# A change to a kernel

A Trainium2 kernel in Tile. Each change is traced through the code before it is run; then its result is given, and at the end why.

## The inputs

From the reference program:

~~~python
D_MODEL = 2048
BATCH = 1
SEQ = 256
DEPTH = 2
CHUNK = 64
EPS = 1e-6
D_POOL = D_MODEL // 2
POOL_WINDOWS = (2, 4, 8, 16)
N_POOL_GROUPS = len(POOL_WINDOWS)
POOL_GROUP = D_POOL // N_POOL_GROUPS
D_CONV = D_MODEL // 2
CONV_K = 31
D_AB_IN = D_POOL + 2 * D_CONV
D_SHORT = D_MODEL
SHORT_K = 3
D_FF = 4 * D_MODEL
N_EVEN = (DEPTH + 1) // 2
N_ODD = DEPTH // 2
kernel_name = "hybrid_pool_conformer_shortconv_trunk"
_drawn_inputs = setup_inputs
def setup_inputs(seed: int = 0) -> dict:
    key = jax.random.key(seed)
    ks = jax.random.split(key, 20)
    f32 = jnp.float32
    def nrm(k, shape, scale):
        return jax.random.normal(k, shape, f32) * scale
    def gain(k, shape):
        return 1.0 + 0.02 * jax.random.normal(k, shape, f32)
    return {
        "x": jax.random.normal(ks[0], (BATCH, SEQ, D_MODEL), f32),
        "mix_pre_g": gain(ks[1], (DEPTH, D_MODEL)),
        "mix_post_g": gain(ks[2], (DEPTH, D_MODEL)),
        "ffn_pre_g": gain(ks[3], (DEPTH, D_MODEL)),
        "ffn_post_g": gain(ks[4], (DEPTH, D_MODEL)),
        "ab_w_in": nrm(ks[5], (N_EVEN, D_MODEL, D_AB_IN), D_MODEL ** -0.5),
        "pool_w": nrm(ks[6], (N_EVEN, N_POOL_GROUPS, POOL_GROUP, POOL_GROUP), POOL_GROUP ** -0.5),
        "pool_scale": 1.0 + 0.1 * jax.random.normal(ks[7], (N_EVEN, D_POOL), f32),
        "conv_w": nrm(ks[8], (N_EVEN, CONV_K, D_CONV), CONV_K ** -0.5),
        "conv_b": nrm(ks[9], (N_EVEN, D_CONV), 0.02),
        "conv_ln_g": gain(ks[10], (N_EVEN, D_CONV)),
        "conv_ln_b": nrm(ks[11], (N_EVEN, D_CONV), 0.02),
        "ab_w_out": nrm(ks[12], (N_EVEN, D_POOL + D_CONV, D_MODEL), (D_POOL + D_CONV) ** -0.5),
        "sc_w_in": nrm(ks[13], (N_ODD, D_MODEL, 3 * D_SHORT), D_MODEL ** -0.5),
        "sc_conv_w": nrm(ks[14], (N_ODD, SHORT_K, D_SHORT), SHORT_K ** -0.5),
        "sc_w_out": nrm(ks[15], (N_ODD, D_SHORT, D_MODEL), D_SHORT ** -0.5),
        "ffn_w1": nrm(ks[16], (DEPTH, D_MODEL, D_FF), D_MODEL ** -0.5),
        "ffn_w2": nrm(ks[17], (DEPTH, D_FF, D_MODEL), D_FF ** -0.5),
    }
def setup_inputs(seed=0):
    import zlib
    import numpy as np
    out = dict(_drawn_inputs(seed))
    spreads = {}
    factors = {'ffn_pre_g': 2.874,
     'ffn_post_g': 3.341,
     'conv_ln_g': 14.47,
     'conv_ln_b': 14.358,
     'mix_post_g': 2.958,
     'pool_scale': 5.002}
    for name, (base, spread) in spreads.items():
        noise = np.random.default_rng([zlib.crc32(name.encode()), seed]).standard_normal(out[name].shape)
        drawn = base * np.exp(spread * noise) if base else spread * noise
        out[name] = __import__('jax').numpy.asarray(drawn.astype(out[name].dtype))
    for name, factor in factors.items():
        out[name] = (out[name] * factor).astype(out[name].dtype)
    return out
~~~

## The kernel

This version passes the check below.

~~~python
from contextlib import ExitStack
import numpy as np
import concourse.bass as bass
import concourse.tile as tile
from concourse import mybir
from concourse.masks import make_identity
from concourse._compat import with_exitstack
F32 = mybir.dt.float32
F32R = mybir.dt.float32r
BF16 = mybir.dt.bfloat16
AF = mybir.ActivationFunctionType
ALU = mybir.AluOpType
P = 128
D = 2048
T = 256
NT = T // P
KT = D // P
CB = 512
NCB = D // CB
DFF = 4 * D
DP = D // 2
PG = DP // 4
CONV_K = 31
HALO = CONV_K - 1
WINDOWS = (2, 4, 8, 16)
EPS = 1e-6
@with_exitstack
def trunk_kernel(
    ctx: ExitStack,
    tc: tile.TileContext,
    x, mix_pre_g, mix_post_g, ffn_pre_g, ffn_post_g, ab_w_in, pool_w, pool_scale,
    conv_w, conv_b, conv_ln_g, conv_ln_b, ab_w_out, sc_w_in, sc_conv_w, sc_w_out,
    ffn_w1, ffn_w2, pool_win, inv_cnt, out,
):
    nc = tc.nc
    pe, act, dve, pool = nc.tensor, nc.scalar, nc.vector, nc.gpsimd
    cst = ctx.enter_context(tc.tile_pool(name="cst", bufs=1))
    wp = ctx.enter_context(tc.tile_pool(name="wp", bufs=9))
    xp = ctx.enter_context(tc.tile_pool(name="xp", bufs=4))
    ap_ = ctx.enter_context(tc.tile_pool(name="ap", bufs=3))
    mp = ctx.enter_context(tc.tile_pool(name="mp", bufs=2))
    tp = ctx.enter_context(tc.tile_pool(name="tp", bufs=6))
    sp = ctx.enter_context(tc.tile_pool(name="sp", bufs=8))
    ps_g = ctx.enter_context(tc.tile_pool(name="ps_g", bufs=4, space=bass.MemoryType.PSUM))
    ps_t = ctx.enter_context(tc.tile_pool(name="ps_t", bufs=2, space=bass.MemoryType.PSUM))
    ps_c = ctx.enter_context(tc.tile_pool(name="ps_c", bufs=2, space=bass.MemoryType.PSUM))
    uid = [0]
    def nm(s):
        uid[0] += 1
        return f"{s}_{uid[0]}"
    def t512(shape=(P, CB), dt=F32):
        return tp.tile(list(shape), dt, tag="t512", name=nm("t"))
    def small(n=1):
        return sp.tile([P, n], F32, tag="sm", name=nm("sm"), padded_shape=[P, 4])
    def psg():
        return ps_g.tile([P, CB], F32, tag="g", name=nm("pg"))
    def pst():
        return ps_t.tile([P, CB], F32, tag="t", name=nm("pt"))
    xs = [cst.tile([P, D], F32, tag=f"x{t}", name=f"x{t}") for t in range(NT)]
    def load_x(t, c):
        cs = slice(c * CB, (c + 1) * CB)
        nc.sync.dma_start(xs[t][:, cs], x[t * P : (t + 1) * P, cs])
    ident = cst.tile([P, P], F32, tag="ident", name="ident")
    make_identity(nc, ident)
    ones = cst.tile([P, P], F32, tag="ones", name="ones")
    pool.memset(ones, 1.0 / DP)
    eps_t = cst.tile([P, 1], F32, tag="eps", name="eps_t")
    pool.memset(eps_t, EPS)
    par = cst.tile([P, 96 + 48 + 248], F32, tag="par", name="par")
    offs = {}
    def par_load(keyed, col, eng=pool):
        rows = t512()[:, :P]
        n = 0
        for key, v in keyed:
            offs.setdefault(key, col + n)
            eng.dma_start(rows[n : n + v.shape[0], :], v)
            n += v.shape[0]
        def tr():
            p = pst()
            pe.transpose(p[:, :n], rows[:n, :], ident[:n, :n])
            act.copy(par[:, col : col + n], p[:, :n])
        return tr
    def chan_rows(src):
        return src.rearrange("l (k p) -> (l k) p", p=P)
    def pcol(key, i):
        o = offs[key] + i
        return par[:, o : o + 1]
    specs = []
    def add_seg(w, k0, nk, c0):
        ids = []
        for k in range(k0, k0 + nk, 2):
            specs.append(
                (w[k * P : (k + 2) * P, c0 : c0 + CB].rearrange("(j p) n -> p j n", p=P), 2)
            )
            ids.append(len(specs) - 1)
        return ids
    seg = {}
    w0 = ab_w_in[0]
    for key, c0 in (("v0", DP), ("g0", 2 * DP), ("v1", DP + CB), ("g1", 2 * DP + CB),
                    ("u0", 0), ("u1", CB)):
        seg[key] = add_seg(w0, 0, KT, c0)
    seg["pw"] = []
    for h in range(2):
        specs.append((pool_w[0, 2 * h : 2 * h + 2].rearrange("g (c p) e -> p (g c) e", p=P), 4))
        seg["pw"].append(len(specs) - 1)
    for h in range(2):
        for cb in range(2):
            seg.setdefault(f"o{cb}a", []).extend(add_seg(ab_w_out[0], 4 * h, 4, cb * CB))
    for cb in (2, 3):
        seg[f"o{cb}a"] = add_seg(ab_w_out[0], 0, 8, cb * CB)
    for cb in (2, 3, 0, 1):
        seg[f"o{cb}b"] = add_seg(ab_w_out[0], 8, 8, cb * CB)
    NE = 8
    def add_ffn(l):
        for e in range(NE):
            for c in range(2):
                seg[f"f1_{l}_{e}_{c}"] = add_seg(ffn_w1[l], 0, KT, (2 * e + c) * CB)
            for cb in range(NCB):
                seg[f"f2_{l}_{e}_{cb}"] = add_seg(ffn_w2[l], 8 * e, 8, cb * CB)
    add_ffn(0)
    for j in range(4):
        for key, c0 in (("C", D), ("u", 2 * D), ("B", 0)):
            seg[f"s{key}{j}"] = add_seg(sc_w_in[0], 0, KT, c0 + j * CB)
    for cb in range(NCB):
        seg[f"so{cb}"] = add_seg(sc_w_out[0], 0, KT, cb * CB)
    add_ffn(1)
    pool_lo = set()
    for key in ("f1_0_0_0", "sC0", "f1_1_0_0"):
        pool_lo |= set(range(seg[key][0], seg[key][0] + 9))
    wt = {}
    nxt = [0]
    lo_eng = [lambda i: dve]
    def prep_to(i):
        while nxt[0] <= min(i, len(specs) - 1):
            src, nj = specs[nxt[0]]
            raw = wp.tile([P, 2 * CB], F32, tag="raw", name=nm("raw"), bufs=4)
            nc.sync.dma_start(raw.rearrange("p (j n) -> p j n", j=nj), src)
            hi = wp.tile([P, 2 * CB], F32R, tag="whi", name=nm("whi"))
            lo = wp.tile([P, 2 * CB], F32R, tag="wlo", name=nm("wlo"))
            act.copy(hi, raw)
            (pool if nxt[0] in pool_lo else lo_eng[0](nxt[0])).tensor_tensor(lo, raw, hi.bitcast(F32), ALU.subtract)
            wt[nxt[0]] = (hi, lo)
            nxt[0] += 1
    AHEAD = 8
    bg = []
    def run_bg(n=7):
        while bg and n > 0:
            bg.pop(0)()
            n -= 1
    tasks = []
    def later(d, fn):
        tasks.append([d, fn])
    def tick():
        run_bg()
        for task in tasks:
            task[0] -= 1
        while True:
            due = [task for task in tasks if task[0] <= 0]
            if not due:
                break
            tasks.remove(due[0])
            due[0][1]()
    def mms(ps, lhs, ids, k0, start, stop):
        prep_to(ids[-1])
        n = 2 * len(ids)
        for i, c in enumerate(ids):
            if i and i % 2 == 0:
                tick()
            hi, lo = wt[c]
            for j in range(2):
                k = 2 * i + j
                lh, ll = lhs(k0 + k)
                wh = hi[:, j * CB : (j + 1) * CB]
                wl = lo[:, j * CB : (j + 1) * CB]
                pe.matmul(ps, lh, wh, start=start and k == 0, stop=False)
                pe.matmul(ps, lh, wl, start=False, stop=False)
                pe.matmul(ps, ll, wh, start=False, stop=stop and k == n - 1)
        tick()
    def ahead(ids, t):
        n = len(ids)
        prep_to(ids[-1] + (AHEAD // 2 if t == 0 else AHEAD))
    def split_cols(p, col0, dst, scale_cols):
        hi, lo = dst
        for j in range(4):
            pj = p[:, j * P : (j + 1) * P]
            act.activation(hi[:, col0 + j, :], pj, AF.Copy, scale=scale_cols[j])
        for j in range(4):
            pj = p[:, j * P : (j + 1) * P]
            dve.scalar_tensor_tensor(
                lo[:, col0 + j, :], pj, scale_cols[j], hi[:, col0 + j, :].bitcast(F32),
                ALU.mult, ALU.subtract,
            )
    def split_plain(src, hi, lo):
        act.copy(hi, src)
        dve.tensor_tensor(lo, src, hi.bitcast(F32), ALU.subtract)
    def transpose4(src, p):
        for j in range(4):
            pe.transpose(p[:, j * P : (j + 1) * P], src[:, j * P : (j + 1) * P], ident)
    xT = {}
    def new_xT(t):
        for h in range(2):
            xT[t, h] = (
                xp.tile([P, 8, P], F32R, tag="xh", name=nm("xh")),
                xp.tile([P, 8, P], F32R, tag="xl", name=nm("xl")),
            )
    def lhs_x(t):
        def f(k):
            hi, lo = xT[t, k // 8]
            return hi[:, k % 8, :], lo[:, k % 8, :]
        return f
    def norm_chunk(t, c, gkey, gbase):
        p = pst()
        transpose4(xs[t][:, c * CB : (c + 1) * CB], p)
        split_cols(p, 4 * (c % 2), xT[t, c // 2], [pcol(gkey, gbase + 4 * c + j) for j in range(4)])
    def sumsq(parts):
        s = small()
        dve.tensor_reduce(s, parts, mybir.AxisListType.X, ALU.add)
        return s
    def row_ssq(t):
        parts = small(4)
        for c in range(4):
            junk = tp.tile([P, CB], BF16, tag="junk", name=nm("junk"), bufs=2)
            act.activation(junk, xs[t][:, c * CB : (c + 1) * CB], AF.Square,
                           accum_out=parts[:, c : c + 1])
        v = small()
        dve.tensor_scalar(v, sumsq(parts), 1.0 / D, EPS, ALU.mult, ALU.add)
        return v
    def rsqrt(v, y=None, root=None):
        s = small()
        if root:
            root(s)
        else:
            act.activation(s, v, AF.Sqrt)
        y = y or small()
        dve.reciprocal(y, s)
        h = small()
        dve.scalar_tensor_tensor(h, y, v, y, ALU.mult, ALU.mult)
        dve.tensor_scalar(h, h, -0.5, 1.5, ALU.mult, ALU.add)
        dve.tensor_tensor(y, y, h, ALU.mult)
        return y
    ms, rr, nparts = {}, {}, {}
    def row_scale(t):
        rr[t] = sp.tile([P, 1], F32, tag="rr", name=nm("rr"), bufs=4)
        rsqrt(row_ssq(t), rr[t])
    def post_gain(src, l, cb):
        g = mp.tile([P, CB], F32, tag="gp", name=nm("gp"))
        nc.sync.dma_start(g, src[l, cb * CB : (cb + 1) * CB].partition_broadcast(P))
        return g
    def close_row(t, s, nxt_gain, final=False):
        if not final:
            new_xT(t)
        for c in range(4):
            cs = slice(c * CB, (c + 1) * CB)
            if final and c == 0:
                for q in (slice(0, CB // 2), slice(CB // 2, CB)):
                    dve.scalar_tensor_tensor(xs[t][:, q], ms[t][:, q], s, xs[t][:, q],
                                             ALU.mult, ALU.add)
                    nc.sync.dma_start(out[t * P : (t + 1) * P, q], xs[t][:, q])
                continue
            dve.scalar_tensor_tensor(xs[t][:, cs], ms[t][:, cs], s, xs[t][:, cs], ALU.mult, ALU.add)
            if final:
                nc.sync.dma_start(out[t * P : (t + 1) * P, cs], xs[t][:, cs])
            else:
                later(2 + (c + 1) // 2, lambda c=c: norm_chunk(t, c, *nxt_gain))
    for t in range(NT):
        new_xT(t)
    first = par_load((("mix_pre", chan_rows(mix_pre_g)),), 0, act)
    ps_v = [psg(), psg()]
    def first_mm(t, i):
        lhs = lhs_x(t)
        hi, lo = wt[seg["v0"][i]]
        for k in (2 * i, 2 * i + 1):
            lh, ll = lhs(k)
            sl = slice((k % 2) * CB, (k % 2 + 1) * CB)
            pe.matmul(ps_v[t], lh, hi[:, sl], start=k == 0, stop=False)
            pe.matmul(ps_v[t], lh, lo[:, sl], start=False, stop=False)
            pe.matmul(ps_v[t], ll, hi[:, sl], start=False, stop=k == KT - 1)
    def first_norm(t, c):
        norm_chunk(t, c, "mix_pre", 0)
    first()
    for c in range(NCB):
        load_x(0, c)
        if c == 0:
            prep_to(0)
        load_x(1, c)
        first_norm(0, c)
        first_norm(1, c)
        for i in (2 * c, 2 * c + 1):
            prep_to(i)
            for t in range(NT):
                first_mm(t, i)
    rest = [
        par_load((("ffn_pre", chan_rows(ffn_pre_g)), ("conv_b", chan_rows(conv_b)),
                  ("ln_g", chan_rows(conv_ln_g)), ("ln_b", chan_rows(conv_ln_b)),
                  ("pool_scale", chan_rows(pool_scale))), 32),
        par_load((("scw", chan_rows(sc_conv_w[0])),), 96),
        par_load((("cw", chan_rows(conv_w[0])[:124]),), 144),
        par_load((("cw2", chan_rows(conv_w[0])[124:]),), 268),
    ]
    for t in range(NT):
        row_scale(t)
    for i, tr in enumerate(rest):
        later(1 + i, tr)
    pp = mp.tile([P, 8, HALO + T], F32, tag="m", name="pp")
    pool.memset(pp[:, :, :HALO], 0.0)
    cs_ = mp.tile([P, 8, T], F32, tag="m", name="cs_")
    def conv_half(h):
        accs = [ps_c.tile([P, 2, T], F32, tag="c", name=nm("acc")) for _ in range(2)]
        for k in range(CONV_K):
            for i in range(4):
                def op(k=k, i=i):
                    ct = 4 * h + i
                    a = accs[i // 2][:, i % 2, :]
                    src = pp[:, ct, k : k + T]
                    wcol = pcol("cw", k * 8 + ct)
                    if k == 0:
                        dve.tensor_scalar(a, src, wcol, pcol("conv_b", ct), ALU.mult, ALU.add)
                    else:
                        dve.scalar_tensor_tensor(a, src, wcol, a, ALU.mult, ALU.add)
                bg.append(op)
        for i in range(2):
            bg.append(lambda i=i: act.copy(cs_[:, 4 * h + 2 * i : 4 * h + 2 * i + 2, :], accs[i]))
    def gate_t(h, t, gl):
        p = pst()
        transpose4(gl, p)
        act.copy(
            pp[:, 4 * h : 4 * h + 4, HALO + t * P : HALO + (t + 1) * P],
            p.rearrange("p (c n) -> p c n", c=4),
        )
        if t == NT - 1:
            conv_half(h)
    uh, ul = {}, {}
    yT = {}
    pd_, pwin, icnt = {}, [], {}
    def load_pool():
        for s in range(2):
            raw = wp.tile([P, 2 * CB], F32, tag="raw", name=nm("rw"), bufs=4)
            nc.sync.dma_start(raw, pool_win[:, s * 1024 : (s + 1) * 1024])
            w = ap_.tile([P, 2 * CB], F32R, tag="ah" if s == 0 else "al", name=nm("pwin"))
            act.copy(w, raw)
            pwin.append(w)
    def pool_sum(g):
        ic = t512((P, T))
        nc.sync.dma_start(ic, inv_cnt[g * T : (g + 1) * T].partition_broadcast(P))
        p = pst()
        for c in range(2):
            ct = 2 * g + c
            o = p[:, c * T : (c + 1) * T]
            n = 0
            for s in range(2):
                for m in (uh[s], ul[s]):
                    pe.matmul(o, m[:, ct * P : (ct + 1) * P], pwin[s][:, g * T : (g + 1) * T],
                              start=n == 0, stop=n == 3)
                    n += 1
        pd = t512((P, 2, T))
        dve.tensor_tensor(
            pd, p.rearrange("p (c n) -> p c n", c=2),
            ic.unsqueeze(1).to_broadcast([P, 2, T]), ALU.mult,
        )
        ph = tp.tile([P, 2, T], F32R, tag="ph", name=nm("ph"), bufs=2)
        pl = tp.tile([P, 2, T], F32R, tag="pl", name=nm("pl"), bufs=2)
        split_plain(pd, ph, pl)
        pd_[g] = (ph, pl)
    def new_yT(i):
        yT[i] = (
            xp.tile([P, 4, T], F32R, tag="xh", name=nm("yh")),
            xp.tile([P, 4, T], F32R, tag="xl", name=nm("yl")),
        )
    def pool_mix(g):
        ph, pl = pd_[g]
        wh, wl = wt[seg["pw"][g // 2]]
        if g % 2 == 0:
            new_yT(g // 2)
        yh, yl = yT[g // 2]
        q = pst()
        for e in range(2):
            o = q[:, e * T : (e + 1) * T]
            n = 0
            for c in range(2):
                base = ((g % 2) * 2 + c) * 256 + e * P
                sh, sl_ = wh[:, base : base + P], wl[:, base : base + P]
                for a, b in ((sh, ph), (sl_, ph), (sh, pl)):
                    pe.matmul(o, a, b[:, c, :], start=n == 0, stop=n == 5)
                    n += 1
            kt = 2 * g + e
            sc = pcol("pool_scale", kt)
            act.activation(yh[:, kt % 4, :], o, AF.Copy, scale=sc)
            dve.scalar_tensor_tensor(yl[:, kt % 4, :], o, sc, yh[:, kt % 4, :].bitcast(F32),
                                     ALU.mult, ALU.subtract)
    vps = {}
    for t in range(NT):
        vps[t] = ps_v[t]
    for key in ("g0", "v1", "g1", "u0", "u1"):
        h = int(key[1])
        ids = seg[key]
        if key == "g0":
            lo_eng[0] = lambda i: pool
        if key == "u0":
            load_pool()
        for t in range(NT):
            ahead(ids, t)
            ps = psg()
            mms(ps, lhs_x(t), ids, 0, True, True)
            if key[0] == "v":
                vps[t] = ps
            elif key[0] == "g":
                sg = t512()
                act.activation(sg, ps, AF.Sigmoid, scale=rr[t])
                gl = t512()
                dve.scalar_tensor_tensor(gl, vps[t], rr[t], sg, ALU.mult, ALU.mult)
                later(1, lambda h=h, t=t, gl=gl: gate_t(h, t, gl))
            else:
                if h == 0:
                    uh[t] = ap_.tile([P, DP], F32R, tag="ah", name=nm("uh"))
                    ul[t] = ap_.tile([P, DP], F32R, tag="al", name=nm("ul"))
                sl = slice(h * CB, (h + 1) * CB)
                act.activation(uh[t][:, sl], ps, AF.Copy, scale=rr[t])
                dve.scalar_tensor_tensor(
                    ul[t][:, sl], ps, rr[t], uh[t][:, sl].bitcast(F32), ALU.mult, ALU.subtract
                )
        if key[0] == "u":
            prep_to(seg["pw"][-1])
            for i in range(2):
                later(1 + i, lambda g=2 * h + i: pool_sum(g))
                later(3 + i, lambda g=2 * h + i: pool_mix(g))
    def lhs_y(t):
        def f(k):
            hi, lo = yT[k // 4]
            return hi[:, k % 4, t * P : (t + 1) * P], lo[:, k % 4, t * P : (t + 1) * P]
        return f
    def ln_stats(t):
        xc = cs_[:, :, t * P : (t + 1) * P]
        mean = pst()[:, :P]
        for ct in range(8):
            pe.matmul(mean, ones, xc[:, ct, :], start=ct == 0, stop=ct == 7)
        dve.tensor_tensor(xc, xc, mean.unsqueeze(1).to_broadcast([P, 8, P]), ALU.subtract)
        sqs = []
        for h in range(2):
            sq = t512((P, 4, P))
            act.activation(sq, xc[:, 4 * h : 4 * h + 4, :], AF.Square)
            sqs.append(sq)
        later(1, lambda: ln_apply(t, xc, sqs))
    def ln_apply(t, xc, sqs):
        tsl = slice(t * P, (t + 1) * P)
        var = pst()[:, :P]
        for ct in range(8):
            pe.matmul(var, ones, sqs[ct // 4][:, ct % 4, :], start=ct == 0, stop=ct == 7)
        v = t512((P, P))
        dve.tensor_scalar(v, var, EPS, None, ALU.add)
        s = t512((P, P))
        act.activation(s, v, AF.Sqrt)
        y = t512((P, P))
        dve.reciprocal(y, s)
        dve.tensor_tensor(v, v, y, ALU.mult)
        dve.tensor_tensor(v, v, y, ALU.mult)
        dve.tensor_scalar(v, v, -0.5, 1.5, ALU.mult, ALU.add)
        dve.tensor_tensor(y, y, v, ALU.mult)
        dve.tensor_tensor(xc, xc, y.unsqueeze(1).to_broadcast([P, 8, P]), ALU.mult)
        for h in range(2):
            z = t512((P, 4, P))
            for i in range(4):
                ct = 4 * h + i
                dve.tensor_scalar(z[:, i, :], xc[:, ct, :], pcol("ln_g", ct), pcol("ln_b", ct),
                                  ALU.mult, ALU.add)
            sg = t512((P, 4, P))
            act.activation(sg, z, AF.Sigmoid)
            if t == NT - 1 and h == 1:
                warm = small()
                act.activation(warm, sg[:, 0, 0:1], AF.Sqrt)
            dve.tensor_tensor(z, z, sg, ALU.mult)
            hi, lo = yT[2 + h]
            split_plain(z, hi[:, :, tsl], lo[:, :, tsl])
    def mix_evac(t, cb, ps, gp, parts):
        junk = tp.tile([P, CB], BF16, tag="junk", name=nm("junk"), bufs=2)
        i = nparts[t] = nparts.get(t, -1) + 1
        act.activation(junk, ps, AF.Square, accum_out=parts[t][:, i % 4 : i % 4 + 1])
        dve.tensor_tensor(ms[t][:, cb * CB : (cb + 1) * CB], ps, gp, ALU.mult)
    def mix_close(t, parts, nxt_gain, final=False):
        base = small()
        dve.tensor_scalar(base, sumsq(parts[t][:, :3]), 1.0 / D, EPS, ALU.mult, ALU.add)
        last = parts[t][:, 3:4]
        v = small()
        dve.scalar_tensor_tensor(v, last, 1.0 / D, base, ALU.mult, ALU.add)
        r = rsqrt(v, root=lambda s: act.activation(s, last, AF.Sqrt, bias=base, scale=1.0 / D))
        close_row(t, r, nxt_gain, final)
    pss = {}
    for h in range(2):
        for cb in range(2):
            ids = seg[f"o{cb}a"][2 * h : 2 * h + 2]
            for t in range(NT):
                prep_to(ids[-1] + 4)
                if h == 0:
                    pss[cb, t] = psg()
                mms(pss[cb, t], lhs_y(t), ids, 4 * h, h == 0, h == 1)
    part = {}
    for t in range(NT):
        part[t] = ap_.tile([P, 2 * CB], F32, tag="ah", name=nm("opart"))
        for cb in range(2):
            act.copy(part[t][:, cb * CB : (cb + 1) * CB], pss[cb, t])
    for cb in (2, 3):
        ids = seg[f"o{cb}a"]
        for t in range(NT):
            prep_to(ids[-1] + 4)
            pss[cb, t] = psg()
            if (cb, t) == (2, 0):
                run_bg(10**6)
                for h in range(2):
                    new_yT(2 + h)
                for i in range(NT):
                    later(1 + i, lambda i=i: ln_stats(i))
            mms(pss[cb, t], lhs_y(t), ids, 0, True, False)
    parts = {t: sp.tile([P, 4], F32, tag="pt", name=nm("parts"), bufs=4) for t in range(NT)}
    lo_eng[0] = lambda i: dve
    for t in range(NT):
        ms[t] = mp.tile([P, D], F32, tag="m", name=nm("m"))
    gps = {}
    for cb, t in ((2, 0), (2, 1), (3, 0), (3, 1), (0, 0), (1, 0), (0, 1), (1, 1)):
        ids = seg[f"o{cb}b"]
        if cb not in gps:
            gps[cb] = post_gain(mix_post_g, 0, cb)
        ahead(ids, t)
        if cb >= 2:
            ps = pss[cb, t]
            mms(ps, lhs_y(t), ids, 8, False, True)
        else:
            ps = psg()
            mms(ps, lhs_y(t), ids, 8, True, True)
            o = part[t][:, cb * CB : (cb + 1) * CB]
            dve.tensor_tensor(o, ps, o, ALU.add)
            ps = o
        mix_evac(t, cb, ps, gps[cb], parts)
        if cb == 1:
            mix_close(t, parts, ("ffn_pre", 0))
    def ffn(l, nxt_gain, final=False):
        for t in range(NT):
            later(3 + t, lambda t=t: row_scale(t))
        parts = {t: sp.tile([P, 4], F32, tag="pt", name=nm("parts"), bufs=4) for t in range(NT)}
        for t in range(NT):
            ms[t] = mp.tile([P, D], F32, tag="m", name=nm("m"))
        for e in range(NE):
            aT = {t: (ap_.tile([P, 8, P], F32R, tag="ah", name=nm("ah")),
                      ap_.tile([P, 8, P], F32R, tag="al", name=nm("al"))) for t in range(NT)}
            for c in range(2):
                ids = seg[f"f1_{l}_{e}_{c}"]
                for t in range(NT):
                    ahead(ids, t)
                    ps = psg()
                    mms(ps, lhs_x(t), ids, 0, True, True)
                    rl = t512()
                    act.activation(rl, ps, AF.Relu, scale=rr[t])
                    a = t512()
                    act.activation(a, rl, AF.Square)
                    def tr(a=a, dst=aT[t], sl=slice(4 * c, 4 * c + 4)):
                        p = pst()
                        transpose4(a, p)
                        split_plain(p.rearrange("p (c n) -> p c n", c=4),
                                    dst[0][:, sl, :], dst[1][:, sl, :])
                    later(1, tr)
            def lhs_a(t):
                hi, lo = aT[t]
                return lambda k: (hi[:, k, :], lo[:, k, :])
            last = e == NE - 1
            order = [(cb, t) for cb in range(NCB) for t in range(NT)]
            if last:
                order = [(0, 0), (1, 0), (0, 1), (1, 1), (2, 0), (3, 0), (2, 1), (3, 1)]
            gps = {}
            for cb, t in order:
                ids = seg[f"f2_{l}_{e}_{cb}"]
                ahead(ids, t)
                ps = psg()
                mms(ps, lhs_a(t), ids, 0, True, True)
                dst = ms[t][:, cb * CB : (cb + 1) * CB]
                if e == 0:
                    act.copy(dst, ps)
                    continue
                dve.tensor_tensor(dst, ps, dst, ALU.add)
                if last:
                    if cb not in gps:
                        gps[cb] = post_gain(ffn_post_g, l, cb)
                    junk = tp.tile([P, CB], BF16, tag="junk", name=nm("junk"), bufs=2)
                    act.activation(junk, dst, AF.Square, accum_out=parts[t][:, cb : cb + 1])
                    eng = pool if final and (cb, t) == (NCB - 1, NT - 1) else dve
                    eng.tensor_tensor(dst, dst, gps[cb], ALU.mult)
                    if cb == NCB - 1:
                        mix_close(t, parts, nxt_gain, final)
    ffn(0, ("mix_pre", KT))
    for t in range(NT):
        later(3 + t, lambda t=t: row_scale(t))
    def sc_pad(j, t, pr, pad, cv):
        p = pst()
        transpose4(pr, p)
        act.copy(pad[:, :, 2 + t * P : 2 + (t + 1) * P], p.rearrange("p (c n) -> p c n", c=4))
        if t < NT - 1:
            return
        for k in range(3):
            for i in range(4):
                wcol = pcol("scw", k * 16 + 4 * j + i)
                if k == 0:
                    dve.tensor_scalar(cv[:, i, :], pad[:, i, :T], wcol, None, ALU.mult)
                else:
                    dve.scalar_tensor_tensor(cv[:, i, :], pad[:, i, k : k + T], wcol,
                                             cv[:, i, :], ALU.mult, ALU.add)
    def sc_gate(j, t, bs, cv):
        p = pst()
        transpose4(bs, p)
        tsl = slice(t * P, (t + 1) * P)
        yv = t512((P, 4, P))
        dve.tensor_tensor(yv, p.rearrange("p (c n) -> p c n", c=4), cv[:, :, tsl], ALU.mult)
        split_plain(yv, yT[j][0][:, :, tsl], yT[j][1][:, :, tsl])
    for j in range(4):
        cg = {}
        pj = mp.tile([P, 2, 4, 2 + T], F32, tag="m", name=nm("pj"))
        pad, cv = pj[:, 0], pj[:, 1, :, :T]
        pool.memset(pad[:, :, :2], 0.0)
        yT[j] = (
            (ap_ if j < 3 else xp).tile([P, 4, T], F32R, tag="ah" if j < 3 else "xh", name=nm("yh")),
            (ap_ if j < 3 else xp).tile([P, 4, T], F32R, tag="al" if j < 3 else "xl", name=nm("yl")),
        )
        for key in ("C", "u", "B"):
            ids = seg[f"s{key}{j}"]
            for t in range(NT):
                ahead(ids, t)
                ps = psg()
                mms(ps, lhs_x(t), ids, 0, True, True)
                if key == "C":
                    cg[t] = t512()
                    act.activation(cg[t], ps, AF.Copy, scale=rr[t])
                elif key == "u":
                    pr = t512()
                    dve.scalar_tensor_tensor(pr, ps, rr[t], cg[t], ALU.mult, ALU.mult)
                    later(1, lambda j=j, t=t, pr=pr, pad=pad, cv=cv: sc_pad(j, t, pr, pad, cv))
                else:
                    bs = t512()
                    act.activation(bs, ps, AF.Copy, scale=rr[t])
                    later(1, lambda j=j, t=t, bs=bs, cv=cv: sc_gate(j, t, bs, cv))
    parts = {t: sp.tile([P, 4], F32, tag="pt", name=nm("parts"), bufs=4) for t in range(NT)}
    for t in range(NT):
        ms[t] = mp.tile([P, D], F32, tag="m", name=nm("m"))
    for cb in range(NCB):
        ids = seg[f"so{cb}"]
        gp = post_gain(mix_post_g, 1, cb)
        for t in range(NT):
            ahead(ids, t)
            ps = psg()
            mms(ps, lhs_y(t), ids, 0, True, True)
            mix_evac(t, cb, ps, gp, parts)
            if cb == NCB - 1:
                mix_close(t, parts, ("ffn_pre", KT))
    ffn(1, None, final=True)
def _constants():
    win = np.zeros((P, 2, 4, T), np.float32)
    inv = np.zeros((4, T), np.float32)
    for g, w in enumerate(WINDOWS):
        for t in range(T):
            cnt = min(t + 1, w)
            inv[g, t] = np.float32(1.0) / np.float32(cnt)
            for s in range(t - cnt + 1, t + 1):
                win[s % P, s // P, g, t] += 1.0
            win[t % P, t // P, g, t] -= cnt
    return win.reshape(P, -1), inv.reshape(-1)
_INS = ["x", "mix_pre_g", "mix_post_g", "ffn_pre_g", "ffn_post_g", "ab_w_in", "pool_w",
        "pool_scale", "conv_w", "conv_b", "conv_ln_g", "conv_ln_b", "ab_w_out", "sc_w_in",
        "sc_conv_w", "sc_w_out", "ffn_w1", "ffn_w2"]
def kernel(**inputs):
    import concourse.bacc as _bacc
    from concourse.bass_utils import run_bass_kernel_spmd as _run
    nc = _bacc.Bacc("TRN2", target_bir_lowering=False, num_devices=1)
    arrays, args = {}, []
    for name in _INS:
        a = np.ascontiguousarray(inputs[name])
        if name == "x":
            a = a.reshape(T, D)
        arrays[f"in_{name}_dram"] = a
        args.append(nc.dram_tensor(f"in_{name}_dram", a.shape, mybir.dt.from_np(a.dtype),
                                   kind="ExternalInput").ap())
    for name, a in zip(("pool_win", "inv_cnt"), _constants()):
        arrays[f"in_{name}_dram"] = a
        args.append(nc.dram_tensor(f"in_{name}_dram", a.shape, mybir.dt.from_np(a.dtype),
                                   kind="ExternalInput").ap())
    args.append(nc.dram_tensor("out_0_dram", (T, D), F32, kind="ExternalOutput").ap())
    with tile.TileContext(nc, schedule_with_timeline_sim=True) as tc:
        trunk_kernel(tc, *args)
    r = _run(nc, [arrays], core_ids=[0])
    return r.results[0]["out_0_dram"].reshape(1, T, D)
~~~

## The check

Each version is built for the chip and then run in the instruction-level simulator with its race detector on. The run must end, and the outputs must be finite and agree with the reference within bounds. A version can fail by a data race, a semaphore race, a deadlock, NaN or inf, wrong values, a read of memory that it has not written, or a refusal by the build. The simulator fills memory that was never written with NaN and refuses most reads of bytes that still belong to an earlier tile. Tile gives a tile its slot at its first write; tiles of one tag take their slots in the order in which the code first writes them, while other ready work may be reordered; a deadlock over slots is found when the kernel is built. The race detector takes semaphore waits and drains, with what follows from them, as order. Queue order serves between TensorE's matmuls and transposes, except in the row-tile case below; on another engine it does not order a compute instruction's write after an earlier compute instruction's read, whatever the distance. It also counts as data races, when nothing orders them, two engines on one PSUM bank and 32-partition quadrant, reads included; two matmuls from different row tiles of one tiling mode into one bank and quadrant; and two Pool instructions in which different Q7 cores both read or both write the same 16 partitions, the cores being counted from each operand's start partition. A wait on an engine's compute instruction covers its earlier compute instructions. Most reads of SBUF or PSUM bytes last written under another tensor's name are refused, padding included.

## Change 1, to the kernel above

~~~diff
--- before.py
+++ after.py
@@ -124,10 +124,11 @@
     for cb in range(NCB):
         seg[f"so{cb}"] = add_seg(sc_w_out[0], 0, KT, cb * CB)
     add_ffn(1)
-    pool_lo = set()
+    pool_lo, lazy_lo = set(), set()
     for key in ("f1_0_0_0", "sC0", "f1_1_0_0"):
-        pool_lo |= set(range(seg[key][0], seg[key][0] + 9))
+        lazy_lo |= set(seg[key])
     wt = {}
+    pending = {}
     nxt = [0]
     lo_eng = [lambda i: dve]
     def prep_to(i):
@@ -138,8 +139,16 @@
             hi = wp.tile([P, 2 * CB], F32R, tag="whi", name=nm("whi"))
             lo = wp.tile([P, 2 * CB], F32R, tag="wlo", name=nm("wlo"))
             act.copy(hi, raw)
-            (pool if nxt[0] in pool_lo else lo_eng[0](nxt[0])).tensor_tensor(lo, raw, hi.bitcast(F32), ALU.subtract)
-            wt[nxt[0]] = (hi, lo)
+            i_, on_pool = nxt[0], nxt[0] in pool_lo
+            def low(raw=raw, hi=hi, lo=lo, on_pool=on_pool, eng=lo_eng[0](i_)):
+                for s in ((slice(0, CB), slice(CB, 2 * CB)) if on_pool else (slice(None),)):
+                    (pool if on_pool else eng).tensor_tensor(
+                        lo[:, s], raw[:, s], hi.bitcast(F32)[:, s], ALU.subtract)
+            if i_ in lazy_lo and not on_pool:
+                pending[i_] = low
+            else:
+                low()
+            wt[i_] = (hi, lo)
             nxt[0] += 1
     AHEAD = 8
     bg = []
@@ -175,6 +184,29 @@
                 pe.matmul(ps, lh, wh, start=start and k == 0, stop=False)
                 pe.matmul(ps, lh, wl, start=False, stop=False)
                 pe.matmul(ps, ll, wh, start=False, stop=stop and k == n - 1)
+        tick()
+    def mms_wide(ps, lhs, ids):
+        n = 2 * len(ids)
+        prep_to(ids[-1])
+        for i, c in enumerate(ids):
+            if i == n // 4:
+                tick()
+            for j in range(2):
+                k = 2 * i + j
+                wh = wt[c][0][:, j * CB : (j + 1) * CB]
+                lh, ll = lhs(k)
+                pe.matmul(ps, lh, wh, start=k == 0, stop=False)
+                pe.matmul(ps, ll, wh, start=False, stop=False)
+        tick()
+        for i, c in enumerate(ids):
+            if i == n // 4:
+                tick()
+            if c in pending:
+                pending.pop(c)()
+            for j in range(2):
+                k = 2 * i + j
+                pe.matmul(ps, lhs(k)[0], wt[c][1][:, j * CB : (j + 1) * CB],
+                          start=False, stop=k == n - 1)
         tick()
     def ahead(ids, t):
         n = len(ids)
@@ -234,9 +266,9 @@
         y = y or small()
         dve.reciprocal(y, s)
         h = small()
-        dve.scalar_tensor_tensor(h, y, v, y, ALU.mult, ALU.mult)
+        dve.tensor_scalar(h, y, v, y, ALU.mult, ALU.mult)
         dve.tensor_scalar(h, h, -0.5, 1.5, ALU.mult, ALU.add)
-        dve.tensor_tensor(y, y, h, ALU.mult)
+        dve.tensor_scalar(y, y, h, None, ALU.mult)
         return y
     ms, rr, nparts = {}, {}, {}
     def row_scale(t):
@@ -480,7 +512,7 @@
         dve.tensor_scalar(base, sumsq(parts[t][:, :3]), 1.0 / D, EPS, ALU.mult, ALU.add)
         last = parts[t][:, 3:4]
         v = small()
-        dve.scalar_tensor_tensor(v, last, 1.0 / D, base, ALU.mult, ALU.add)
+        dve.tensor_scalar(v, last, 1.0 / D, base, ALU.mult, ALU.add)
         r = rsqrt(v, root=lambda s: act.activation(s, last, AF.Sqrt, bias=base, scale=1.0 / D))
         close_row(t, r, nxt_gain, final)
     pss = {}
@@ -545,7 +577,10 @@
                 for t in range(NT):
                     ahead(ids, t)
                     ps = psg()
-                    mms(ps, lhs_x(t), ids, 0, True, True)
+                    if (e, c, t) == (0, 0, 0):
+                        mms_wide(ps, lhs_x(t), ids)
+                    else:
+                        mms(ps, lhs_x(t), ids, 0, True, True)
                     rl = t512()
                     act.activation(rl, ps, AF.Relu, scale=rr[t])
                     a = t512()
@@ -573,14 +608,13 @@
                 if e == 0:
                     act.copy(dst, ps)
                     continue
-                dve.tensor_tensor(dst, ps, dst, ALU.add)
+                dve.tensor_tensor(ps if last else dst, ps, dst, ALU.add)
                 if last:
                     if cb not in gps:
                         gps[cb] = post_gain(ffn_post_g, l, cb)
                     junk = tp.tile([P, CB], BF16, tag="junk", name=nm("junk"), bufs=2)
-                    act.activation(junk, dst, AF.Square, accum_out=parts[t][:, cb : cb + 1])
-                    eng = pool if final and (cb, t) == (NCB - 1, NT - 1) else dve
-                    eng.tensor_tensor(dst, dst, gps[cb], ALU.mult)
+                    act.activation(junk, ps, AF.Square, accum_out=parts[t][:, cb : cb + 1])
+                    dve.tensor_tensor(dst, ps, gps[cb], ALU.mult)
                     if cb == NCB - 1:
                         mix_close(t, parts, nxt_gain, final)
     ffn(0, ("mix_pre", KT))
@@ -621,7 +655,10 @@
             for t in range(NT):
                 ahead(ids, t)
                 ps = psg()
-                mms(ps, lhs_x(t), ids, 0, True, True)
+                if (j, key, t) == (0, "C", 0):
+                    mms_wide(ps, lhs_x(t), ids)
+                else:
+                    mms(ps, lhs_x(t), ids, 0, True, True)
                 if key == "C":
                     cg[t] = t512()
                     act.activation(cg[t], ps, AF.Copy, scale=rr[t])
~~~

### Trace

1. The hunks in order.
- H1: `pool_lo` becomes empty; `lazy_lo` holds the 8 spec ids of each of `f1_0_0_0`, `sC0`, `f1_1_0_0`.
- H2: in `prep_to`, the `lo` subtraction becomes the closure `low`, parked in `pending` for lazy ids. It touches tags `raw` (`bufs=4`), `whi` and `wlo` (pool `wp`, 9 slots each).
- H3: new `mms_wide`: first all `wh` matmuls of a segment, then per chunk the pending `low` and the `wl` matmuls, into one `psg()` bank.
- H4: `rsqrt` uses `tensor_scalar` with [P,1] pointer scalars.
- H5: `mix_close` uses `tensor_scalar` with an immediate and the pointer `base`.
- H6: `ffn` calls `mms_wide` at `(e, c, t) == (0, 0, 0)`.
- H7: on the last `e`, the sum is written into `ps` (PSUM); the Square and the gain read `ps`; the Pool variant goes.
- H8: the short-conv loop calls `mms_wide` at `(0, "C", 0)`.

2. H1 and H2, what each lazy chunk now holds. `add_seg(w, 0, KT, ...)` with KT = 16 and step 2 gives 8 chunks; call those of `f1_0_0_0` c0..c7. For each, `prep_to` emits `nc.sync.dma_start(raw..., src)` and `act.copy(hi, raw)`. `on_pool` is always false, so `pending[i_] = low`. In the passing code `raw` had its last reader in the same `prep_to` trip. Now its last reader is `low`, emitted only at `pending.pop(c)()` in the second loop of `mms_wide`. A `raw` slot is freed only after all readers of the tile.

3. When are the chunks prepared? Segment order ends `o2b, o3b, o0b, o1b`, each of 4 chunks, and `f1_0_0_0` follows `o1b` directly. In the loop over `(cb, t)`, `ahead` calls `prep_to(ids[-1] + (4 if t == 0 else 8))`.
- (3,1): o3b last + 8 = o1b last.
- (0,0): no new chunk.
- (1,0): o1b last + 4 = c3, so c0..c3 are loaded.
- (0,1): o0b last + 8 = c3 again.
- (1,1): o1b last + 8 = c7, so c4..c7 are loaded.
- `ffn(0)`, first trip: `ahead(ids, 0)` reaches c7 + 4, which is d0..d3 of `f1_0_0_1`; these are not lazy.

All of these are traced before `mms_wide`, so before any `low` of c0..c7.

4. The `raw` slots by hand, 4 in all.
- raw(c0)..raw(c3) take the four slots, once the o1b chunks release them.
- raw(c4) needs a free slot, so one of low(c0)..low(c3) must have run.

Question: is this already a cycle? `low(c0)` reads raw(c0) and hi(c0) and writes lo(c0). None of these depends on c4 as data. It is traced late, but ready work may be reordered, and on data alone the scheduler could run low(c0) early and free the slot. This point does not settle the matter; the `wlo` tag has to be checked.

5. The `wlo` first-write order. A tile receives its slot at its first write, and tiles of one tag are first written in the order the code writes them. The code writes the `wlo` tiles in this order:
- lo of the o1b chunks;
- lo(d0)..lo(d3), from `low()` called at once inside `ahead(ids, 0)` in `ffn`;
- lo(c0)..lo(c7), inside `mms_wide`.

So the first write of lo(c0) comes after the first writes of lo(d0)..lo(d3). `low(d0)` reads raw(d0), which has to be loaded first.

6. The `raw` first-write order is c0..c7, then d0..d3. raw(d0) therefore comes after raw(c4)..raw(c7). The chain:
- raw(c4) needs a slot held by c0..c3, freed only by `low(c0..c3)`;
- `low(c0)` first-writes lo(c0), ordered after lo(d3), and low(c1..c3) come later still;
- lo(d0) needs raw(d0), ordered after raw(c4).

The loop closes on itself. With four slots held by c0..c3, no reordering of ready work breaks it, since both orders are fixed by tag. This is a slot deadlock on every schedule, found when the kernel is built.

7. Does a tick release anything in between? `tick` runs `bg` and `tasks` only; neither holds `low`. The sole caller of `pending.pop` is `mms_wide`. `load_pool` uses `raw` much earlier and releases through `act.copy(w, raw)`. Nothing opens the cycle.

8. The `whi` tag, for a second look. It has 9 slots; c0..c7 take 8, d0 the ninth, and hi(d1) needs one of these nine released. For hi(c0), that needs low(c0) and the matmuls of t = 0 and t = 1 on c0. In the passing code lo(c0) was written early, so those matmuls could finish. Now lo(c0) follows lo(d1), which reads hi(d1), so hi(c0) cannot be released for hi(d1).

9. The same pattern at H8 and layer 1. For `sC0`, the last `f2_0_7_3` trip with t = 1 prepares all 8 lazy chunks, then `ahead(ids, 0)` prepares 4 chunks of `su0` with immediate `low()`. `f1_1_0_0` after `so3` repeats it. Both carry the cycle of step 6, later in the program.

10. H3 arithmetic. n = 16; `start=k == 0` is on the first `lh, wh` matmul only; `stop=k == n - 1` is on the last `wl` matmul. All three products per k are present. The Trainium skill, page "PSUM — Partial Sum Buffer", states that a matmul without the first flag adds where the bit is set, so the reordered group sums correctly. Ticks between use `pst()`, a different pool and bank.

Reads of `xT`: `close_row(0)` queues `norm_chunk` with delays 2, 3, 3, 4. `mms` for (0,1) is traced before it? The order is (1,0), (0,1), (1,1), so two calls of one inner tick plus one final tick each follow, 4 ticks in total. All four chunks of xT[0] are written before `mms_wide`, and that read is covered.

11. H4 and H5. `tensor_scalar(h, y, v, y, mult, mult)` gives y·v·y with two fp32 [P,1] pointers. The Trainium skill, page "VectorE: DVE Perf Modes", requires two such scalars to share a dtype, and both come from F32 tiles. `tensor_scalar(y, y, h, None, mult)` gives y·h. `tensor_scalar(v, last, 1.0 / D, base, mult, add)` equals the old expression. The values are unchanged.

12. H7. `dve.tensor_tensor(ps, ps, dst, add)` has one PSUM tensor input and an fp32 PSUM output, a 4-byte write. The Square on ScalarE and the multiply on VectorE both read `ps`; Tile serializes two engines on one bank within a tensor. `dst` is read by the add and overwritten later as a tracked tile access. The next user of that bank opens with `start=True`. The result matches the old path.

13. Weighing. H3 to H7 are legal and keep the values. The deferred `low` creates a cycle between the `wlo` first-write order and the 4 `raw` slots (step 6). The argument rests on the stated per-tag write order, under which the cycle is certain. The forecast is a slot deadlock at `f1_0_0_0`, reported at build time before any simulation.

Verdict before the run: it deadlocks (chance of passing: 7 in 100).

### Result

The version deadlocked.

~~~text
DeadlockException: Deadlock detected!
Tile raw_435_2409 (needed by I-2410, InstDMACopy from kernel.py::138) is waiting for a slot of tag 'raw' of pool 'wp' (bufs=4); all of that tag's slots are held by raw_408_2296, raw_411_2301, raw_414_2306, raw_417_2311.
Tile gp_1461_7667 (needed by I-7668, InstDMACopy from kernel.py::279) is waiting for a slot of tag 'gp' of pool 'mp' (bufs=2); all of that tag's slots are held by gp_1427_7499, gp_1442_7554.
If the tiles on a line above must be live at the same time, raise bufs= for their tag or give some of them another tag.
  line 718, in kernel: with tile.TileContext(nc, schedule_with_timeline_sim=True) as tc:
~~~

## Trying a fix

Steps 5 and 6 found this fault. `raw_435_2409` is chunk c4 of `f1_0_0_0`, traced at trip (1,1). The four holders, `raw_408_2296` to `raw_417_2311`, are c0 to c3, all parked in `pending` under `bufs=4`. The `gp_1461_7667` line is likely a consequence, not a second fault.

~~~diff
--- before.py
+++ after.py
@@ -134,4 +134,6 @@
     def prep_to(i):
         while nxt[0] <= min(i, len(specs) - 1):
+            while len(pending) > 3:
+                pending.pop(min(pending))()
             src, nj = specs[nxt[0]]
             raw = wp.tile([P, 2 * CB], F32, tag="raw", name=nm("raw"), bufs=4)
@@ -576,5 +578,6 @@
                 ids = seg[f"f1_{l}_{e}_{c}"]
                 for t in range(NT):
-                    ahead(ids, t)
+                    if (e, c, t) != (0, 0, 0):
+                        ahead(ids, t)
                     ps = psg()
                     if (e, c, t) == (0, 0, 0):
@@ -654,5 +657,6 @@
             ids = seg[f"s{key}{j}"]
             for t in range(NT):
-                ahead(ids, t)
+                if (j, key, t) != (0, "C", 0):
+                    ahead(ids, t)
                 ps = psg()
                 if (j, key, t) == (0, "C", 0):
~~~

At most four chunks stay parked: low(c0) to low(c3) are traced before raw(c4) to raw(c7). Without `ahead` on the wide trips, no later chunk is traced before low(c7), so `raw`, `whi` and `wlo` all keep chunk order. The t = 1 trip then prepares eight chunks, whose tiles wait only for traced readers. No tile or buffer is added. The remaining risk is a fault in the PSUM sum or another tag that the deadlock hid; the code suggests none. Chance of passing: 87 in 100.

The patched version passed the check.

The pass confirms that the three edits together cure the fault in the check; the patched version was not run on a chip. No edit was tested alone. "whose tiles wait only for traced readers" is false: hi(d1) waits for c0's t = 1 matmuls, traced after that `ahead`, as in the original kernel. The patch gives up the deferral past the `wh` matmuls for the first four chunks of each wide segment, and prefetch tracing on wide trips.

## Why change 1 failed

The deciding rule is Tile's, as the check states it: tiles of one tag are first written in code order. It ties `lo` of a parked chunk behind `lo` of every chunk whose `low()` was called earlier, even when its own operands are ready. Before the change, the subtraction stood in the same `prep_to` trip as the load, so the orders of `raw`, `whi` and `wlo` agreed chunk by chunk.

On a chip. The build stops while the instructions are being ordered, so no program exists and nothing reaches a chip.

The trace in hindsight. Step 6 decided it, on the prefetch count of step 3 and the `wlo` order of step 5; these steps hold. Step 9 slips: the `f2_0_7_3` trip with t = 1 prepares only the last four chunks of `sC0`, since the trip with t = 0 has already loaded the first four. The cycle claimed there is unaffected. The result settles the doubt of step 4: reordering did not run `low(c0)` early. The patched version has neither the cycle of step 6 nor the repeats of step 9, because no later chunk is traced before the last parked `low` of a wide segment. Steps 10 to 12 concern legality and values, of which the failing build never reached the values; the patched version keeps those hunks and passed.

To carry over. When a change defers the last reader of a staging tile, count how many tiles of that tag the prefetch loads before the deferred call against `bufs`. Then check whether the deferred instruction's output tag is first written by later chunks that need the same staging slots.
